# Distance between the U-row and V-row gathers in the expert stage's gpsimd queue

A Trainium2 kernel in raw Bass, reviewed for correctness before it was run.

## The reference

~~~python
import math
import jax, jax.numpy as jnp
from jax import lax
import numpy as np
D_MODEL = 1024
BATCH = 1
SEQ = 512
DEPTH = 1
DEC_BATCH = 8
DEC_SEQ = 4
PAST_LEN = 2048
PAGE_SIZE = 128
HEAD_DIM = 64
EPS = 1e-6
ROPE_THETA = 10000.0
SSM_WIDTH = 512
SSM_GROUP = 16
SSM_GROUPS = SSM_WIDTH // SSM_GROUP
SSM_STATE = 64
DT_MIN = 1e-3
DT_MAX = 1e-1
SWA_Q_HEADS = 4
SWA_KV_HEADS = 2
SWA_REP = SWA_Q_HEADS // SWA_KV_HEADS
SWA_WIDTH = SWA_Q_HEADS * HEAD_DIM
SWA_KV_WIDTH = SWA_KV_HEADS * HEAD_DIM
WINDOW = 128
MEM_TOKENS = 256
MEM_HEADS = 4
MEM_WIDTH = MEM_HEADS * HEAD_DIM
MIX_WIDTH = SSM_WIDTH + SWA_WIDTH + MEM_WIDTH
IN_WIDTH = SSM_WIDTH + SWA_WIDTH + 2 * SWA_KV_WIDTH + MEM_WIDTH
SPLITS = (SSM_WIDTH, SSM_WIDTH + SWA_WIDTH, SSM_WIDTH + SWA_WIDTH + SWA_KV_WIDTH,
          SSM_WIDTH + SWA_WIDTH + 2 * SWA_KV_WIDTH)
PEER_HEADS = 8
PEER_KEYS = 128
PEER_EXPERTS = PEER_KEYS * PEER_KEYS
PEER_TOPK = 16
PEER_QDIM = 256
PEER_HALF = PEER_QDIM // 2
PEER_CHUNK = 256
kernel_name = 'hymba_s5_swa_sink_memx_peer_step'
def rms_norm(x, g):
    xf = x.astype(jnp.float32)
    y = xf * lax.rsqrt(jnp.mean(xf * xf, axis=-1, keepdims=True) + EPS)
    return (y * g.astype(jnp.float32)).astype(x.dtype)
def rope(x, pos):
    half = x.shape[-1] // 2
    inv = ROPE_THETA ** (-jnp.arange(half, dtype=jnp.float32) / half)
    ang = pos.astype(jnp.float32)[:, None] * inv[None, :]
    cos = jnp.cos(ang)[:, None, :]
    sin = jnp.sin(ang)[:, None, :]
    xf = x.astype(jnp.float32)
    x1, x2 = xf[..., :half], xf[..., half:]
    return jnp.concatenate([x1 * cos - x2 * sin, x2 * cos + x1 * sin], axis=-1).astype(x.dtype)
def _complex_affine_combine(left, right):
    ar1, ai1, br1, bi1 = left
    ar2, ai2, br2, bi2 = right
    return (ar2 * ar1 - ai2 * ai1, ar2 * ai1 + ai2 * ar1,
            ar2 * br1 - ai2 * bi1 + br2, ar2 * bi1 + ai2 * br1 + bi2)
def s5_mixer(u, s0_re, s0_im, log_dt, a_re, a_im, b_re, b_im, c_re, c_im, d_skip, w_glu, b_glu):
    f32 = jnp.float32
    B, T, _ = u.shape
    uf = u.astype(f32).reshape(B, T, SSM_GROUPS, SSM_GROUP)
    dt = jnp.exp(log_dt.astype(f32))
    ar, ai = a_re.astype(f32), a_im.astype(f32)
    mag = jnp.exp(ar * dt)
    lam_re = mag * jnp.cos(ai * dt)
    lam_im = mag * jnp.sin(ai * dt)
    den = ar * ar + ai * ai
    z_re = ((lam_re - 1.0) * ar + lam_im * ai) / den
    z_im = (lam_im * ar - (lam_re - 1.0) * ai) / den
    br, bi = b_re.astype(f32), b_im.astype(f32)
    bb_re = z_re[..., None] * br - z_im[..., None] * bi
    bb_im = z_re[..., None] * bi + z_im[..., None] * br
    bu_re = jnp.einsum('gnc,btgc->btgn', bb_re, uf)
    bu_im = jnp.einsum('gnc,btgc->btgn', bb_im, uf)
    s0r, s0i = s0_re.astype(f32), s0_im.astype(f32)
    bu_re = bu_re.at[:, 0].add(lam_re * s0r - lam_im * s0i)
    bu_im = bu_im.at[:, 0].add(lam_re * s0i + lam_im * s0r)
    lr = jnp.broadcast_to(lam_re, bu_re.shape)
    li = jnp.broadcast_to(lam_im, bu_im.shape)
    _, _, s_re, s_im = lax.associative_scan(_complex_affine_combine, (lr, li, bu_re, bu_im), axis=1)
    y = (jnp.einsum('gcn,btgn->btgc', c_re.astype(f32), s_re)
         - jnp.einsum('gcn,btgn->btgc', c_im.astype(f32), s_im)
         + d_skip.astype(f32) * uf)
    y = jax.nn.gelu(y.reshape(B, T, SSM_WIDTH), approximate=False)
    y = y * jax.nn.sigmoid(y @ w_glu.astype(f32) + b_glu.astype(f32))
    return y.astype(u.dtype), s_re[:, -1], s_im[:, -1]
def sink_attention(q, k, v, qpos, kpos, sinks):
    s = jnp.einsum('...qkrd,...skd->...krqs', q, k, preferred_element_type=jnp.float32) * HEAD_DIM ** -0.5
    diff = qpos[..., :, None] - kpos[..., None, :]
    valid = (diff >= 0) & (diff < WINDOW) & (kpos[..., None, :] >= 0)
    s = jnp.where(valid[..., None, None, :, :], s, -jnp.inf)
    sk = sinks.astype(jnp.float32).reshape(SWA_KV_HEADS, SWA_REP)[:, :, None, None]
    m = jnp.maximum(jnp.max(s, axis=-1, keepdims=True), sk)
    p = jnp.exp(s - m)
    p = p / (jnp.sum(p, axis=-1, keepdims=True) + jnp.exp(sk - m))
    return jnp.einsum('...krqs,...skd->...qkrd', p.astype(v.dtype), v)
def swa_prompt(q, k, v, sinks):
    B, T = q.shape[0], q.shape[1]
    nb = T // WINDOW
    qb = q.reshape(B, nb, WINDOW, SWA_KV_HEADS, SWA_REP, HEAD_DIM)
    kb = k.reshape(B, nb, WINDOW, SWA_KV_HEADS, HEAD_DIM)
    vb = v.reshape(B, nb, WINDOW, SWA_KV_HEADS, HEAD_DIM)
    padw = ((0, 0), (1, 0), (0, 0), (0, 0), (0, 0))
    kk = jnp.concatenate([jnp.pad(kb, padw)[:, :-1], kb], axis=2)
    vv = jnp.concatenate([jnp.pad(vb, padw)[:, :-1], vb], axis=2)
    pos = jnp.arange(T, dtype=jnp.int32).reshape(nb, WINDOW)
    kpos = jnp.concatenate([pos - WINDOW, pos], axis=1)
    o = sink_attention(qb, kk, vv, pos, kpos, sinks)
    return o.reshape(B, T, SWA_WIDTH)
def memory_kv(mem, mem_norm_g, w_mem_kv, mem_k_norm):
    B, M, _ = mem.shape
    kv = (rms_norm(mem, mem_norm_g) @ w_mem_kv).reshape(B, M, 2, MEM_HEADS, HEAD_DIM)
    return rms_norm(kv[:, :, 0], mem_k_norm), kv[:, :, 1]
def memory_attention(q, k, v):
    s = jnp.einsum('bthd,bmhd->bhtm', q, k, preferred_element_type=jnp.float32) * HEAD_DIM ** -0.5
    p = jax.nn.softmax(s, axis=-1).astype(v.dtype)
    o = jnp.einsum('bhtm,bmhd->bthd', p, v)
    return o.reshape(o.shape[0], o.shape[1], MEM_WIDTH)
def peer_ffn(xn, wq, k1, k2, u_tab, v_tab):
    shp = xn.shape
    x2 = xn.reshape(-1, D_MODEL)
    n = x2.shape[0]
    c = PEER_CHUNK
    pad = (-n) % c
    xp = jnp.pad(x2, ((0, pad), (0, 0))).reshape(-1, c, D_MODEL)
    def block(xc):
        q = (xc @ wq).reshape(c, PEER_HEADS, 2, PEER_HALF)
        s1 = jnp.einsum('chd,kd->chk', q[:, :, 0], k1, preferred_element_type=jnp.float32)
        s2 = jnp.einsum('chd,kd->chk', q[:, :, 1], k2, preferred_element_type=jnp.float32)
        v1, i1 = lax.top_k(s1, PEER_TOPK)
        v2, i2 = lax.top_k(s2, PEER_TOPK)
        cand = (v1[..., :, None] + v2[..., None, :]).reshape(c, PEER_HEADS, PEER_TOPK * PEER_TOPK)
        sc, ci = lax.top_k(cand, PEER_TOPK)
        ia = jnp.take_along_axis(i1, ci // PEER_TOPK, axis=-1)
        ib = jnp.take_along_axis(i2, ci % PEER_TOPK, axis=-1)
        expert = ia * PEER_KEYS + ib
        gate = jax.nn.softmax(sc, axis=-1)
        a = jnp.einsum('chkd,cd->chk', u_tab[expert], xc, preferred_element_type=jnp.float32)
        wgt = (gate * jax.nn.gelu(a, approximate=False)).astype(xc.dtype)
        return jnp.einsum('chk,chkd->cd', wgt, v_tab[expert])
    y = lax.map(block, xp).reshape(-1, D_MODEL)[:n]
    return y.reshape(shp)
def hybrid_layer(x, s0_re, s0_im, win_k, win_v, mem_k, mem_v, start,
                 norm1_g, w_in, log_dt, a_re, a_im, b_re, b_im, c_re, c_im, d_skip, w_glu, b_glu,
                 swa_q_norm, swa_k_norm, swa_sinks, mem_q_norm, w_out, norm2_g,
                 peer_wq, peer_k1, peer_k2, peer_u, peer_v):
    B, T, _ = x.shape
    pos = start + jnp.arange(T, dtype=jnp.int32)
    xn = rms_norm(x, norm1_g)
    u, q, k, v, qm = jnp.split(xn @ w_in, SPLITS, axis=-1)
    o_ssm, s_re, s_im = s5_mixer(u, s0_re, s0_im, log_dt, a_re, a_im, b_re, b_im,
                                 c_re, c_im, d_skip, w_glu, b_glu)
    q = rope(rms_norm(q.reshape(B, T, SWA_Q_HEADS, HEAD_DIM), swa_q_norm), pos)
    k = rope(rms_norm(k.reshape(B, T, SWA_KV_HEADS, HEAD_DIM), swa_k_norm), pos)
    v = v.reshape(B, T, SWA_KV_HEADS, HEAD_DIM)
    q = q.reshape(B, T, SWA_KV_HEADS, SWA_REP, HEAD_DIM)
    w = min(WINDOW, PAST_LEN)
    if win_k is None:
        o_swa = swa_prompt(q, k, v, swa_sinks)
        new_k, new_v = k[:, T - w:], v[:, T - w:]
    else:
        k_all = jnp.concatenate([win_k.astype(k.dtype), k], axis=1)
        v_all = jnp.concatenate([win_v.astype(v.dtype), v], axis=1)
        kpos = jnp.concatenate([start - w + jnp.arange(w, dtype=jnp.int32), pos])
        o_swa = sink_attention(q, k_all, v_all, pos, kpos, swa_sinks).reshape(B, T, SWA_WIDTH)
        new_k, new_v = k_all[:, -w:], v_all[:, -w:]
    qm = rms_norm(qm.reshape(B, T, MEM_HEADS, HEAD_DIM), mem_q_norm)
    o_mem = memory_attention(qm, mem_k.astype(qm.dtype), mem_v.astype(qm.dtype))
    mixed = jnp.concatenate([o_ssm, o_swa.astype(x.dtype), o_mem.astype(x.dtype)], axis=-1)
    x = x + mixed @ w_out
    x = x + peer_ffn(rms_norm(x, norm2_g), peer_wq, peer_k1, peer_k2, peer_u, peer_v)
    return x, s_re, s_im, new_k, new_v
def setup_inputs(seed: int = 0) -> dict:
    key = jax.random.key(seed)
    ks = iter(jax.random.split(key, 48))
    f32 = jnp.float32
    def nrm(shape, scale):
        return scale * jax.random.normal(next(ks), shape, f32)
    def gain(shape):
        return 1.0 + 0.05 * jax.random.normal(next(ks), shape, f32)
    L = DEPTH
    w = min(WINDOW, PAST_LEN)
    G, N, C = SSM_GROUPS, SSM_STATE, SSM_GROUP
    n_idx = jnp.arange(N, dtype=f32)
    return {
        'x_prompt': nrm((BATCH, SEQ, D_MODEL), 1.0),
        'x_sample': nrm((DEC_BATCH, DEC_SEQ, D_MODEL), 1.0),
        'state_ssm_re': nrm((L, DEC_BATCH, G, N), 0.1),
        'state_ssm_im': nrm((L, DEC_BATCH, G, N), 0.1),
        'cache_win_k': nrm((L, DEC_BATCH, w, SWA_KV_HEADS, HEAD_DIM), 1.0),
        'cache_win_v': nrm((L, DEC_BATCH, w, SWA_KV_HEADS, HEAD_DIM), 1.0),
        'cache_mem_k': nrm((L, DEC_BATCH, MEM_TOKENS, MEM_HEADS, HEAD_DIM), 1.0),
        'cache_mem_v': nrm((L, DEC_BATCH, MEM_TOKENS, MEM_HEADS, HEAD_DIM), 1.0),
        'mem_prompt': nrm((BATCH, MEM_TOKENS, D_MODEL), 1.0),
        'norm1_g': gain((L, D_MODEL)),
        'w_in': nrm((L, D_MODEL, IN_WIDTH), D_MODEL ** -0.5),
        'ssm_log_dt': jax.random.uniform(next(ks), (L, G, N), f32, math.log(DT_MIN), math.log(DT_MAX)),
        'ssm_a_re': -0.5 * jnp.exp(0.02 * jax.random.normal(next(ks), (L, G, N), f32)),
        'ssm_a_im': math.pi * n_idx + 0.01 * jax.random.normal(next(ks), (L, G, N), f32),
        'ssm_b_re': nrm((L, G, N, C), C ** -0.5),
        'ssm_b_im': nrm((L, G, N, C), C ** -0.5),
        'ssm_c_re': nrm((L, G, C, N), 0.5),
        'ssm_c_im': nrm((L, G, C, N), 0.5),
        'ssm_d': nrm((L, G, C), 1.0),
        'w_glu': nrm((L, SSM_WIDTH, SSM_WIDTH), SSM_WIDTH ** -0.5),
        'b_glu': nrm((L, SSM_WIDTH), 0.02),
        'swa_q_norm': gain((L, HEAD_DIM)),
        'swa_k_norm': gain((L, HEAD_DIM)),
        'swa_sinks': nrm((L, SWA_Q_HEADS), 0.5),
        'mem_norm_g': gain((L, D_MODEL)),
        'w_mem_kv': nrm((L, D_MODEL, 2 * MEM_WIDTH), D_MODEL ** -0.5),
        'mem_q_norm': gain((L, HEAD_DIM)),
        'mem_k_norm': gain((L, HEAD_DIM)),
        'w_out': nrm((L, MIX_WIDTH, D_MODEL), MIX_WIDTH ** -0.5),
        'norm2_g': gain((L, D_MODEL)),
        'peer_wq': nrm((L, D_MODEL, PEER_HEADS * PEER_QDIM), D_MODEL ** -0.5),
        'peer_k1': nrm((L, PEER_KEYS, PEER_HALF), PEER_HALF ** -0.5),
        'peer_k2': nrm((L, PEER_KEYS, PEER_HALF), PEER_HALF ** -0.5),
        'peer_u': nrm((L, PEER_EXPERTS, D_MODEL), D_MODEL ** -0.5),
        'peer_v': nrm((L, PEER_EXPERTS, D_MODEL), PEER_HEADS ** -0.5),
    }
def reference(x_prompt, x_sample, state_ssm_re, state_ssm_im, cache_win_k, cache_win_v,
              cache_mem_k, cache_mem_v, mem_prompt, norm1_g, w_in, ssm_log_dt, ssm_a_re, ssm_a_im,
              ssm_b_re, ssm_b_im, ssm_c_re, ssm_c_im, ssm_d, w_glu, b_glu, swa_q_norm, swa_k_norm,
              swa_sinks, mem_norm_g, w_mem_kv, mem_q_norm, mem_k_norm, w_out, norm2_g,
              peer_wq, peer_k1, peer_k2, peer_u, peer_v):
    y_p, y_s = x_prompt, x_sample
    p_sr, p_si, p_wk, p_wv, p_mk, p_mv = [], [], [], [], [], []
    s_sr, s_si, s_wk, s_wv = [], [], [], []
    for l in range(DEPTH):
        shared = (norm1_g[l], w_in[l], ssm_log_dt[l], ssm_a_re[l], ssm_a_im[l], ssm_b_re[l],
                  ssm_b_im[l], ssm_c_re[l], ssm_c_im[l], ssm_d[l], w_glu[l], b_glu[l],
                  swa_q_norm[l], swa_k_norm[l], swa_sinks[l], mem_q_norm[l], w_out[l], norm2_g[l],
                  peer_wq[l], peer_k1[l], peer_k2[l], peer_u[l], peer_v[l])
        mk, mv = memory_kv(mem_prompt, mem_norm_g[l], w_mem_kv[l], mem_k_norm[l])
        zeros = jnp.zeros((y_p.shape[0], SSM_GROUPS, SSM_STATE), jnp.float32)
        y_p, sr, si, wk, wv = hybrid_layer(y_p, zeros, zeros, None, None, mk, mv, 0, *shared)
        p_sr.append(sr); p_si.append(si); p_wk.append(wk); p_wv.append(wv)
        p_mk.append(mk); p_mv.append(mv)
        y_s, sr, si, wk, wv = hybrid_layer(y_s, state_ssm_re[l], state_ssm_im[l], cache_win_k[l],
                                           cache_win_v[l], cache_mem_k[l], cache_mem_v[l],
                                           PAST_LEN, *shared)
        s_sr.append(sr); s_si.append(si); s_wk.append(wk); s_wv.append(wv)
    return (y_p, y_s,
            jnp.stack(p_sr), jnp.stack(p_si), jnp.stack(p_wk), jnp.stack(p_wv),
            jnp.stack(p_mk), jnp.stack(p_mv),
            jnp.stack(s_sr), jnp.stack(s_si), jnp.stack(s_wk), jnp.stack(s_wv))
_drawn_inputs = setup_inputs
def setup_inputs(seed=0):
    import zlib
    import numpy as np
    out = dict(_drawn_inputs(seed))
    spreads = {}
    factors = {'ssm_a_re': 18.47,
     'b_glu': 16.62,
     'swa_q_norm': 5.37,
     'swa_sinks': 29.991,
     'mem_q_norm': 6.211}
    for name, (base, spread) in spreads.items():
        noise = np.random.default_rng([zlib.crc32(name.encode()), seed]).standard_normal(out[name].shape)
        drawn = base * np.exp(spread * noise) if base else spread * noise
        out[name] = __import__('jax').numpy.asarray(drawn.astype(out[name].dtype))
    for name, factor in factors.items():
        out[name] = (out[name] * factor).astype(out[name].dtype)
    return out
~~~

## The kernel before

This version passed the check below.

Parts that the change does not touch are left out, as marked.

~~~python
from contextlib import ExitStack
import numpy as np
import concourse.bass as bass
from concourse import mybir
from concourse.alu_op_type import AluOpType as ALU
ACT = mybir.ActivationFunctionType
AX = mybir.AxisListType
F32 = mybir.dt.float32
BF16 = mybir.dt.bfloat16
U32 = mybir.dt.uint32
P = 128
D = 1024
KD = D // P
SEQ, NSEQ, DSEQ = 512, 8, 4
NSMP = NSEQ * DSEQ
T = SEQ + NSMP
NT = 5
ROWS = [P, P, P, P, NSMP]
HD = 64
EPS = 1e-6
WIN = 128
MEM = 256
G, N, C = 32, 64, 16
GP = G // 2
CH = 8
NJ = SEQ // CH
COLS = NJ + NSEQ
ROWH, ROWK = 6, 10
ZW = 768
UW = 512
PH, PK, TOPK = 8, 128, 16
CAND = 80
BIG = 3.0e38
SLOTS = PH * TOPK
# ... lines 35 to 46 left out
class Stage:
# ... lines 48 to 54 left out
    def sb(self, name, shape, dt=F32):
        return self.ctx.enter_context(self.nc.sbuf_tensor(f"sb_{self.name}_{name}", shape, dt, side=self.side))
    def ps(self, name, shape, dt=F32):
        return self.ctx.enter_context(self.nc.psum_tensor(f"sb_{self.name}_{name}", shape, dt))
    def sem(self, name):
        return self.ctx.enter_context(self.nc.semaphore(f"sb_{self.name}_{name}"))
    def block(self):
        return self.nc.Block()
def project(nc, d, K):
    with Stage(nc, "proj") as S:
# ... lines 65 to 73 left out
        NJOB = NT + 2
# ... lines 75 to 259 left out
def attend(nc, d, K):
    with Stage(nc, "att") as S:
# ... lines 262 to 293 left out
        NU = len(units)
# ... lines 295 to 307 left out
        with S.block() as block:
# ... lines 309 to 412 left out
            def _(dve):
                step = Chain(dve, s_v)
                dve.wait_ge(s_in, 64)
                SCALE = float(HD) ** -0.5
                def maxima(n):
# ... lines 418 to 429 left out
                    elif kind == "swin":
                        W = NSEQ * WIN
# ... lines 432 to 509 left out
def ssm(nc, d, K):
    with Stage(nc, "ssm") as S:
# ... lines 512 to 516 left out
        L = S.sb("L", [P, 3, CH + 1, GP])
        Lrev = S.sb("Lrev", [P, 2, CH, GP])
        bb = S.sb("bb", [P, 2, GP, C])
        Q = S.sb("Q", [P, 2, GP, CH + 1, C])
        tmp = S.sb("tmp", [P, 2, GP, CH + 1, C])
        W = S.sb("W", [P, 2, GP, CH, C])
        WT = S.sb("WT", [P, 2, GP, P])
        ZK = S.sb("ZK", [C, G, (CH - 1) * C + P])
        dI = S.sb("dI", [C, G, C])
        MT = S.sb("MT", [P, G, P])
        uch = S.sb("uch", [NJ + 2 * NSEQ, CH, UW])
        U = S.sb("U", [P, G, NJ + 2 * NSEQ])
        V = tmp[:, :, :, :, :].rearrange("p a g t c -> p (a g t c)")[:, 0:2 * GP * (NJ + 2 * NSEQ)]\
# ... lines 530 to 539 left out
        NC = NJ + 2 * NSEQ
# ... lines 541 to 570 left out
        NB = 8
        UB = 6
        ub = [range(i, min(i + UB, G)) for i in range(0, G, UB)]
        VB = 3
# ... lines 575 to 805 left out
                        for ri in range(2):
                            mm = pe.matmul(o, SPv[h, ri, g // 2, :], Q[h, ri, g // 2, 1:CH + 1, :], start=False, stop=(ri == 1))
                    mm.then_inc(s_ym, 1)
def mix(nc, d, K):
    with Stage(nc, "mix", "right") as S:
        wg = S.sb("wg", [P, 4, 512])
        bg = S.sb("bg", [P, 4])
        wo = S.sb("wo", [P, KD, D])
        g2 = S.sb("g2", [P, D])
        yT = S.sb("yT", [P, 4, CH, COLS])
        sg = S.sb("sg", [P, 2, 4, COLS])
        square = S.sb("square", [P, D])
        ss = S.sb("ss", [P, NT])
        pp = S.ps("pp", [P, 2, 2, 512])
        pq = S.ps("pq", [P, 4, 512])
        s_in = S.sem("glu_landed")
        s_wo = S.sem("wout_landed")
        s_yt = S.sem("y_turned")
        s_ye = S.sem("y_out")
        s_gm = S.sem("glu_summed")
        s_sg = S.sem("sigmoids")
        s_gl = S.sem("glu_done")
        s_om = S.sem("out_summed")
        s_h = S.sem("residual")
        s_ss = S.sem("squares")
        s_std = S.sem("std")
        s_xn = S.sem("normed")
        s_v = S.sem("dve_chain")
        with S.block() as block:
            @block.sync
            def _(sp):
                sp.dma_start(wg[:, :, :], d["w_glu"]).then_inc(s_in, 16)
                sp.dma_start(bg[:, :], d["b_glu"]).then_inc(s_in, 16)
                sp.dma_start(g2[:, :], d["g2"]).then_inc(s_in, 16)
                sp.dma_start(wo[:, :, :], d["w_out"]).then_inc(s_wo, 16)
                sp.dma_start(K.wq[:, :, :], d["wq"]).then_inc(K.s_wq, 16)
            @block.tensor
            def _(pe):
                for n in range(8):
                    kc, th = n // 2, n % 2
                    if n >= 4:
                        pe.wait_ge(s_ye, n - 3)
                    for t in range(4):
                        mm = pe.transpose(pq[:, n % 4, t * COLS:(t + 1) * COLS],
                                          K.y[0:COLS, th * 4 + t, kc * P:(kc + 1) * P], K.ident[:COLS, :COLS])
                    mm.then_inc(s_yt, 1)
                pe.wait_ge(s_in, 48)
                pe.wait_ge(s_ye, 8)
                for n in range(8):
                    co, th = n // 2, n % 2
                    if n >= 4:
                        pe.wait_ge(s_sg, n - 3)
                    for kc in range(4):
                        mm = pe.matmul(pq[:, n % 4, 0:4 * COLS], wg[:, kc, co * P:(co + 1) * P],
                                       yT[:, kc, th * 4:(th + 1) * 4, :], start=(kc == 0), stop=(kc == 3))
                    mm.then_inc(s_gm, 1)
                pe.wait_ge(s_wo, 16)
                pe.wait_ge(s_gl, 8)
                for i in range(NT):
                    r = ROWS[i]
                    if i >= 2:
                        pe.wait_ge(s_h, i - 1)
                    for k in range(KD):
                        for c in range(2):
                            mm = pe.matmul(pp[:r, i % 2, c, :], K.mixedT[:, k, i * P:i * P + r], wo[:, k, c * 512:(c + 1) * 512],
                                           start=(k == 0), stop=(k == KD - 1))
                    mm.then_inc(s_om, 1)
            @block.scalar
            def _(act):
                for n in range(8):
                    kc, th = n // 2, n % 2
                    act.wait_ge(s_yt, n + 1)
                    act.activation(yT[:, kc, th * 4:(th + 1) * 4, :], pq[:, n % 4, 0:4 * COLS].rearrange("p (t j) -> p t j", j=COLS),
                                   ACT.Copy).then_inc(s_ye, 1)
                act.wait_ge(s_in, 48)
                for n in range(8):
                    co = n // 2
                    act.wait_ge(s_gm, n + 1)
                    if n >= 2:
                        act.wait_ge(s_gl, n - 1)
                    act.activation(sg[:, n % 2, :, :], pq[:, n % 4, 0:4 * COLS].rearrange("p (t j) -> p t j", j=COLS),
                                   ACT.Sigmoid, bias=bg[:, co:co + 1]).then_inc(s_sg, 1)
                for i in range(NT):
                    r = ROWS[i]
                    act.wait_ge(s_h, i + 1)
                    act.activation(square[:r, :], K.x[:r, i, :], ACT.Square, accum_out=ss[:r, i:i + 1]).then_inc(s_ss, 1)
                    act.wait_ge(s_ss, i + 1)
                    act.activation(ss[:r, i:i + 1], ss[:r, i:i + 1], ACT.Sqrt, bias=K.eps[:r, 0:1], scale=1.0 / D).then_inc(s_std, 1)
            @block.vector
            def _(dve):
                step = Chain(dve, s_v)
                for n in range(8):
                    co, th = n // 2, n % 2
                    dve.wait_ge(s_sg, n + 1)
                    prompt = K.mixedT[:, co, 0:SEQ].rearrange("p (j t) -> p t j", t=CH)[:, th * 4:(th + 1) * 4, :]
                    ins = dve.tensor_tensor(prompt, yT[:, co, th * 4:(th + 1) * 4, 0:NJ], sg[:, n % 2, :, 0:NJ], ALU.mult)
                    if th == 0:
                        smp = K.mixedT[:, co, SEQ:T].rearrange("p (b t) -> p t b", t=DSEQ)
                        ins = dve.tensor_tensor(smp, yT[:, co, 0:DSEQ, NJ:COLS], sg[:, n % 2, :, NJ:COLS], ALU.mult)
                    ins.then_inc(s_gl, 1)
                for i in range(NT):
                    r = ROWS[i]
                    dve.wait_ge(s_om, i + 1)
                    dve.tensor_tensor(K.x[:r, i, :], K.x[:r, i, :], pp[:r, i % 2, :, :].rearrange("p a b -> p (a b)"),
                                      ALU.add).then_inc(s_h, 1)
                    dve.wait_ge(s_std, i + 1)
                    step(dve.reciprocal(ss[:r, i:i + 1], ss[:r, i:i + 1]))
                    dve.scalar_tensor_tensor(K.xn[:r, i, :], K.x[:r, i, :], ss[:r, i:i + 1], g2[:r, :], ALU.mult,
                                             ALU.mult).then_inc(s_xn, 1)
def experts(nc, d, K):
    with Stage(nc, "peer") as S:
        RU, RV, RD = 7, 8, 4
        GRP = TOPK
        order = [4, 0, 1, 2, 3]
        count = [SLOTS // 4 if i == 4 else SLOTS for i in order]
        first = [sum(count[:k]) for k in range(NT + 1)]
        steps = [(k, s) for k in range(NT) for s in range(count[k])]
        NS, NG = len(steps), len(steps) // GRP
        NH2 = 2 * PH
        U = S.sb("U", [P, RU, D])
        V = S.sb("V", [P, RV, D])
        dg = S.sb("dg", [P, RD, P])
        a = S.sb("a", [P, 2, GRP])
        ga = S.sb("ga", [P, 2, GRP])
        wt = S.sb("wt", [P, 2, GRP])
        ident4 = S.sb("ident4", [P, NSMP])
        xs = S.sb("xs", [P, D])
        es = S.sb("es", [P, SLOTS // 4], U32)
        gs = S.sb("gs", [P, SLOTS // 4])
        keys = S.sb("keys", [P, 2, PK])
        xnT = S.sb("xnT", [P, KD, P])
        qT = S.sb("qT", [P, NH2, P])
        iota = S.sb("iota", [P, TOPK], BF16)
        iotaf = S.sb("iotaf", [P, TOPK])
        val = S.sb("val", [P, NH2, TOPK])
        idx = S.sb("idx", [P, NH2, TOPK], U32)
        idxb = S.sb("idxb", [P, NH2, TOPK], BF16)
        left = S.sb("left", [P, 4, PK])
        cand = S.sb("cand", [P, PH, CAND])
        cleft = S.sb("cleft", [P, 4, CAND])
        top = S.sb("top", [P, PH, TOPK])
        pos = S.sb("pos", [P, SLOTS], U32)
        t32 = S.sb("t32", [P, SLOTS], U32)
        f = S.sb("f", [P, 4, SLOTS])
        rcb = S.sb("rcb", [P, 2, SLOTS], BF16)
        hot = S.sb("hot", [P, SLOTS, TOPK], BF16)
        ex = S.sb("ex", [P, PH, TOPK])
        dn = S.sb("dn", [P, PH])
        acc = S.ps("acc", [P, 2, 512])
        pq = S.ps("pq", [P, 2, 512])
        psc = S.ps("psc", [P, 4, 512])
        s_keys = S.sem("keys_landed")
        s_xs = S.sem("sample_rows_spread")
        s_es = S.sem("sample_experts_spread")
        s_gs = S.sem("sample_gates_spread")
        s_xt = S.sem("rows_turned")
        s_xe = S.sem("rows_out")
        s_qm = S.sem("queries_summed")
        s_qe = S.sem("queries_out")
        s_sc = S.sem("scores")
        s_sr = S.sem("scores_read")
        s_df = S.sem("differences")
        s_ex = S.sem("exps")
        s_id = S.sem("experts_known")
        s_gt = S.sem("gates_known")
        s_u = [S.sem(f"u_landed{n}") for n in range(RU)]
        s_v = [S.sem(f"v_landed{n}") for n in range(RV)]
        s_dot = S.sem("dots")
        s_ga = S.sem("gelus")
        s_wt = S.sem("weights")
        s_dg = S.sem("diagonals")
        s_mm = S.sem("summed")
        s_y = S.sem("result")
        s_out = S.sem("stored")
        s_ch = S.sem("dve_chain")
        TURN, QUERY, SCORE = 0, (8, 14, 20, 26), (30, 32, 34, 36)
        TURN_OUT, QUERY_OUT, EXPS = 2, (11, 17, 23, 29), 96
        BEST, SUMS, NUMBERS, GATES, RESULT = (56, 62, 68, 74), 82, 92, 8, 15
        with S.block() as block:
            @block.sync
            def _(sp):
                sp.dma_start(keys[:, :, :], d["keys"]).then_inc(s_keys, 16)
                sp.dma_start(iotaf[:, :], d["iota"]).then_inc(s_keys, 16)
                sp.dma_start(ident4[:, :], d["ident4"]).then_inc(s_keys, 16)
                spread = [(slice(q * NSMP, (q + 1) * NSMP), slice(q * SLOTS // 4, (q + 1) * SLOTS // 4)) for q in range(4)]
                for t, c in spread:
                    sp.dma_start(xs[t, :], K.xn[0:NSMP, 4, :]).then_inc(s_xs, 16)
                sp.wait_ge(s_id, 1)
                for t, c in spread:
                    sp.dma_start(es[t, :], K.expert[0:NSMP, 4, c]).then_inc(s_es, 16)
                sp.wait_ge(s_gt, 1)
                for t, c in spread:
                    sp.dma_start(gs[t, :], K.gate[0:NSMP, 4, c]).then_inc(s_gs, 16)
                for k, i in enumerate(order):
                    sp.wait_ge(s_y, k + 1)
                    dst = d["y_s"] if i == 4 else d["y_p"][i * P:(i + 1) * P, :]
                    sp.dma_start(dst, K.x[:ROWS[i], i, :]).then_inc(s_out, 16)
                sp.wait_ge(s_out, 16 * NT)
            @block.gpsimd
            def _(pool):
                LAG = GRP // 2
                def rows(n):
                    k, s = steps[n]
                    return K.expert[:, order[k], s:s + 1] if k else es[:, s:s + 1]
                pool.wait_ge(s_es, 64)
                for n in range(NS + LAG):
                    if n < NS:
                        k, s = steps[n]
                        if k and s == 0:
                            pool.wait_ge(s_id, k + 1)
                        if n >= RU:
                            pool.wait_ge(s_dot, n - RU + 1)
                        pool.indirect_dma_start(U[:, n % RU, :], None, d["peer_u"],
                                                bass.IndirectOffsetOnAxis(ap=rows(n), axis=0)).then_inc(s_u[n % RU], 16)
                    m = n - LAG
                    if m >= 0:
                        if m >= RV:
                            pool.wait_ge(s_mm, m - RV + 1)
                        pool.indirect_dma_start(V[:, m % RV, :], None, d["peer_v"],
                                                bass.IndirectOffsetOnAxis(ap=rows(m), axis=0)).then_inc(s_v[m % RV], 16)
            @block.vector
            def _(dve):
                step = Chain(dve, s_ch)
                tt, ts = dve.tensor_tensor, dve.tensor_scalar
                def best(k, b):
                    r = ROWS[order[k]]
                    n = 4 * k + b
                    dve.wait_ge(s_sc, n + 1)
                    hh = [b * 4 + m for m in range(4)]
                    sc = [psc[:r, b, m * P:(m + 1) * P] for m in range(4)]
                    for m in range(4):
                        ins = dve.max(val[:r, hh[m], 0:8], sc[m])
                    step(ins)
                    for m in range(4):
                        dve.max_index(idx[:r, hh[m], 0:8], val[:r, hh[m], 0:8], sc[m])
                        ins = dve.match_replace(left[:r, m, :], val[:r, hh[m], 0:8], sc[m], -BIG)
                    ins.then_inc(s_sr, 1)
                    dve.wait_ge(s_sr, n + 1)
                    for m in range(4):
                        ins = dve.max(val[:r, hh[m], 8:16], left[:r, m, :])
                    step(ins)
                    for m in range(4):
                        ins = dve.max_index(idx[:r, hh[m], 8:16], val[:r, hh[m], 8:16], left[:r, m, :])
                    step(ins)
                def sums(k):
                    r = ROWS[order[k]]
                    v = val[:r, :, :].rearrange("p (h e) k -> p h e k", e=2)
                    v1, v2 = v[:, :, 0, :], v[:, :, 1, :]
                    tt(cand[:r, :, 0:16], v2, v1[:, :, 0:1].broadcast_to([r, PH, 16]), ALU.add)
                    tt(cand[:r, :, 16:72].rearrange("p h (a b) -> p h a b", b=8), widen(v1[:, :, 1:8], 3, 8),
                       widen(v2[:, :, 0:8], 2, 7), ALU.add)
                    tt(cand[:r, :, 72:80], v1[:, :, 8:16], v2[:, :, 0:1].broadcast_to([r, PH, 8]), ALU.add)
                    step(dve.tensor_copy(idxb[:r, :, :], idx[:r, :, :]))
                    p8 = pos[:r, :].rearrange("p (h k) -> p h k", k=TOPK)
                    for b in range(2):
                        hs = range(b * 4, b * 4 + 4)
                        for h in hs:
                            ins = dve.max(top[:r, h, 0:8], cand[:r, h, :])
                        step(ins)
                        for h in hs:
                            dve.max_index(p8[:, h, 0:8], top[:r, h, 0:8], cand[:r, h, :])
                            ins = dve.match_replace(cleft[:r, h % 4, :], top[:r, h, 0:8], cand[:r, h, :], -BIG)
                        step(ins)
                        for h in hs:
                            ins = dve.max(top[:r, h, 8:16], cleft[:r, h % 4, :])
                        step(ins)
                        for h in hs:
                            ins = dve.max_index(p8[:, h, 8:16], top[:r, h, 8:16], cleft[:r, h % 4, :])
                        step(ins)
                    tt(ex[:r, :, :], top[:r, :, :], top[:r, :, 0:1].broadcast_to([r, PH, TOPK]), ALU.subtract).then_inc(s_df, 1)
                def numbers(k):
                    i = order[k]
                    r = ROWS[i]
                    F = [f[:r, n, :] for n in range(4)]
                    dve.tensor_copy(F[0], pos[:r, :])
                    step(ts(t32[:r, :], pos[:r, :], 56.0, None, ALU.add))
                    step(ts(t32[:r, :], t32[:r, :], 3, None, ALU.logical_shift_right))
                    step(dve.tensor_copy(F[1], t32[:r, :]))
                    step(ts(F[1], F[1], -8.0, 0.0, ALU.add, ALU.max))
                    step(dve.scalar_tensor_tensor(F[1], F[0], -64.0, F[1], ALU.add, ALU.max))
                    ts(F[2], F[1], 1.0, 8.0, ALU.min, ALU.mult)
                    step(dve.scalar_tensor_tensor(F[3], F[1], -8.0, F[0], ALU.mult, ALU.add))
                    step(tt(F[3], F[3], F[2], ALU.subtract))
                    dve.tensor_copy(rcb[:r, 0, :], F[1])
                    step(ts(rcb[:r, 1, :], F[3], 0.0, None, ALU.max))
                    ib = idxb[:r, :, :].rearrange("p (h e) k -> p h e k", e=2)
                    for e in range(2):
                        step(tt(hot[:r, :, :], widen(rcb[:r, e, :], 2, TOPK), widen(iota[:r, :], 1, SLOTS), ALU.is_equal))
                        h4 = hot[:r, :, :].rearrange("p (h k) j -> p h k j", k=TOPK)
                        step(tt(h4, h4, widen(ib[:, :, e, :], 2, TOPK), ALU.mult))
                        step(dve.tensor_reduce(F[e], hot[:r, :, :], AX.X, ALU.add))
                    dve.scalar_tensor_tensor(K.expert[:r, i, :], F[0], float(PK), F[1], ALU.mult, ALU.add).then_inc(s_id, 1)
                def gates(k):
                    i = order[k]
                    r = ROWS[i]
                    dve.wait_ge(s_ex, k + 1)
                    step(dve.tensor_reduce(dn[:r, :], ex[:r, :, :], AX.X, ALU.add))
                    step(dve.reciprocal(dn[:r, :], dn[:r, :]))
                    tt(K.gate[:r, i, :].rearrange("p (h k) -> p h k", k=TOPK), ex[:r, :, :], widen(dn[:r, :], 2, TOPK),
                       ALU.mult).then_inc(s_gt, 1)
                def weights(g):
                    k, s = steps[g * GRP]
                    if s == 0:
                        if k:
                            dve.wait_ge(s_gt, k + 1)
                        else:
                            dve.wait_ge(s_gs, 64)
                    gate = K.gate[:, order[k], s:s + GRP] if k else gs[:, s:s + GRP]
                    dve.wait_ge(s_ga, g + 1)
                    if g >= 2:
                        dve.wait_ge(s_dg, GRP * (g - 1))
                    tt(wt[:, g % 2, :], ga[:, g % 2, :], gate, ALU.mult).then_inc(s_wt, 1)
                def result(k):
                    i = order[k]
                    r = ROWS[i]
                    dve.wait_ge(s_mm, first[k + 1])
                    tt(K.x[:r, i, :], K.x[:r, i, :], acc[:r, :, :].rearrange("p a b -> p (a b)"), ALU.add).then_inc(s_y, 1)
                dve.wait_ge(s_keys, 48)
                step(dve.tensor_copy(iota[:, :], iotaf[:, :]))
                for b in range(4):
                    best(0, b)
                sums(0)
                numbers(0)
                gates(0)
                dve.wait_ge(s_xs, 64)
                for n in range(NS):
                    k, s = steps[n]
                    g = n // GRP
                    if n % GRP == 0 and g >= 2:
                        dve.wait_ge(s_ga, g - 1)
                    if n % GRP == 1 and g >= 1:
                        weights(g - 1)
                    if k and s == GATES:
                        gates(k)
                    if k and s == RESULT:
                        result(k - 1)
                    if k + 1 < NT:
                        at = (2, 6, 10, 14) if k == 0 else BEST
                        if s in at:
                            best(k + 1, at.index(s))
                        if s == (20 if k == 0 else SUMS):
                            sums(k + 1)
                        if s == (24 if k == 0 else NUMBERS):
                            numbers(k + 1)
                    dve.wait_ge(s_u[n % RU], 16 * (n // RU + 1))
                    x = K.xn[:, order[k], :] if k else xs[:, :]
                    dve.tensor_tensor_reduce(U[:, n % RU, :], U[:, n % RU, :], x, 1.0, 0.0, ALU.mult, ALU.add,
                                             a[:, g % 2, n % GRP:n % GRP + 1]).then_inc(s_dot, 1)
                weights(NG - 1)
                result(NT - 1)
            @block.scalar
            def _(act):
                def turned_out(k):
                    r = ROWS[order[k]]
                    act.wait_ge(s_xt, k + 1)
                    act.activation(xnT[:, :, 0:r], pq[:, :, :].rearrange("p a (b t) -> p (a b) t", t=P)[:, :, 0:r],
                                   ACT.Copy).then_inc(s_xe, 1)
                def queries_out(k, b):
                    r = ROWS[order[k]]
                    act.wait_ge(s_qm, 4 * k + b + 1)
                    act.activation(qT[:, 4 * b:4 * b + 4, 0:r], pq[:, b % 2, :].rearrange("p (m t) -> p m t", t=P)[:, :, 0:r],
                                   ACT.Copy).then_inc(s_qe, 1)
                def exps(k):
                    r = ROWS[order[k]]
                    act.wait_ge(s_df, k + 1)
                    act.activation(ex[:r, :, :], ex[:r, :, :], ACT.Exp).then_inc(s_ex, 1)
                for k in range(2):
                    turned_out(k)
                    for b in range(4):
                        queries_out(k, b)
                exps(0)
                for n in range(NS):
                    k, s = steps[n]
                    g = n // GRP
                    if s == (GRP if k == 0 else EXPS) and k + 1 < NT:
                        exps(k + 1)
                    if k and k + 1 < NT:
                        if s == TURN_OUT:
                            turned_out(k + 1)
                        if s in QUERY_OUT:
                            queries_out(k + 1, QUERY_OUT.index(s))
                    if n % GRP == 0:
                        act.wait_ge(s_dot, GRP * (g + 1))
                        if g >= 2:
                            act.wait_ge(s_wt, g - 1)
                        act.activation(ga[:, g % 2, :], a[:, g % 2, :], ACT.Gelu).then_inc(s_ga, 1)
                        act.wait_ge(s_wt, g + 1)
                    if n >= RD:
                        act.wait_ge(s_mm, n - RD + 1)
                    dst, src = (dg[:, n % RD, :], K.ident[:, :]) if k else (dg[:, n % RD, 0:NSMP], ident4[:, :])
                    act.activation(dst, src, ACT.Copy, scale=wt[:, g % 2, n % GRP:n % GRP + 1]).then_inc(s_dg, 1)
            @block.tensor
            def _(pe):
                def turn(k):
                    i = order[k]
                    r = ROWS[i]
                    if k:
                        pe.wait_ge(s_qe, 4 * k)
                    for c in range(KD):
                        mm = pe.transpose(pq[:, c // 4, (c % 4) * P:(c % 4) * P + r], K.xn[:r, i, c * P:(c + 1) * P], K.ident[:r, :r])
                    mm.then_inc(s_xt, 1)
# ... lines 1207 to 1255 left out
def build(nc, d):
    K = Kept()
# ... lines 1258 to 1279 left out
def constants():
    half = HD // 2
    inv = (10000.0 ** (-np.arange(half, dtype=np.float32) / half)).astype(np.float32)
    pos = np.concatenate([np.arange(SEQ), np.tile(2048 + np.arange(DSEQ), NSEQ)]).astype(np.float32)
# ... lines 1284 to 1297 left out
    return {
# ... lines 1299 to 1302 left out
        "iota": np.tile(np.arange(TOPK, dtype=np.float32), (P, 1)),
        "ident": np.eye(P, dtype=np.float32),
        "ident4": np.tile(np.eye(NSMP, dtype=np.float32), (4, 1)),
    }
def layouts(i):
    A = {k: np.asarray(v) for k, v in i.items()}
# ... lines 1309 to 1322 left out
    gains = np.concatenate([np.tile(A["swa_q_norm"], (4, 1)), np.tile(A["swa_k_norm"], (2, 1)),
                            np.tile(A["mem_q_norm"], (4, 1)), np.tile(A["mem_k_norm"], (4, 1))])
# ... lines 1325 to 1356 left out
OUTS = {
# ... lines 1358 to 1361 left out
def program(nc, arrays):
    d = {k: nc.dram_tensor(k, v.shape, mybir.dt.from_np(v.dtype), kind="ExternalInput").ap() for k, v in arrays.items()}
    for k, shape in OUTS.items():
        d[k] = nc.dram_tensor("out_" + k, shape, F32, kind="ExternalOutput").ap()
    d["u_scratch"] = nc.dram_tensor("u_scratch", (T, UW), F32, kind="Internal").ap()
# ... lines 1367 to 1386 left out
~~~

## The change

The expert stage streams one row of `peer_u` and one row of `peer_v` per step through two small rings, both filled by indirect DMAs issued from gpsimd. A V row is needed only after its group of 16 dots has gone through the gelu, the gating and the diagonal build. The change therefore issues V gathers one and a half groups behind the U gathers instead of half a group. The queue then spends less time waiting for V slots to be released and can keep U rows arriving ahead of the dots.

~~~diff
--- before.py
+++ after.py
@@ -1002,9 +1002,9 @@
                     sp.dma_start(dst, K.x[:ROWS[i], i, :]).then_inc(s_out, 16)
                 sp.wait_ge(s_out, 16 * NT)
             @block.gpsimd
             def _(pool):
-                LAG = GRP // 2
+                LAG = GRP + GRP // 2
                 def rows(n):
                     k, s = steps[n]
                     return K.expert[:, order[k], s:s + 1] if k else es[:, s:s + 1]
                 pool.wait_ge(s_es, 64)
~~~

## The check

The check is the build for the chip, then a run in the instruction-level simulator with its race detector on. The run must end, and the outputs must be finite and agree with the reference within bounds. The ways it can end:

A. it passes
B. a data race: two accesses to the same memory (SBUF, PSUM or DRAM) that nothing orders, a PSUM bank conflict among them
C. a semaphore race: a wait that different increments can meet, or an increment or clear that is not ordered with a wait and can change what the wait sees
D. deadlock or hang: instructions wait on each other for ever, whether the build finds the cycle, the simulator stops, or the run times out
E. NaN or inf turns up in an output or on the way
F. wrong values: finite, but they differ from the reference by more than the check allows
G. a read of memory that was never written or still holds another tile's data, or an access out of bounds
H. the build refuses the kernel: no space, an operand or instruction that the hardware rules do not allow, or a check of the builder such as low-precision accumulation
I. the chip stops the program with an error

## The review, before the run

Only gpsimd's issue order changes. Trip `n` issues U gather `n`, then V gather `m = n - 24` (formerly `n - 8`). All waits on this queue block what follows them. The real question is whether any other engine needs a V row before gpsimd can reach it.

**Memory ordering, checked safe**
- U ring: slot `n % 7` is refilled after `pool.wait_ge(s_dot, n - RU + 1)`. The dot itself waits `s_u[n % RU]` at `16 * (n // RU + 1)`.
- V ring: slot `m % 8` is refilled after `pool.wait_ge(s_mm, m - RV + 1)`. One landing semaphore per slot keeps the counts unambiguous.
- Index columns: `es` is written once, and `K.expert` has a separate area per tile. Reading an index 24 trips late is harmless. V gather `m` follows U gather `m`, so the `s_id` wait still covers it.
- Tail: the loop runs to `NS + LAG`, so all 544 V rows are issued.
- Shapes, dtypes, arithmetic and PSUM use do not change.

**How far V can get**

With D dots finished, U gather `n` needs `s_dot >= n - 6`, so the last U issued is D + 6. The last V issued is then at most D + 6 - 24 = D - 18. The PE lines are left out, but the V-slot wait and `first[k + 1]` in `result` both imply one `s_mm` increment per step, made after that step's V row lands. So `s_mm` is at most D - 17.

**Who waits on `s_mm`, directly or through others**
- Start: V 0 follows U 24, which needs 18 dots. Dot 17 comes after `weights(0)`, which needs 16 dots, the gelu and the spread gates (`s_gs`), but no matmul. Safe.
- Gelu of group g: scalar first finishes diagonal 16g-1, which needs `s_mm >= 16g - 4`. V 16g-5 follows U 16g+19, which needs 16g+13 dots. DVE can do 16g+17 dots before `weights(g)` blocks it. Safe.
- `weights(g)` also needs `s_dg >= 16*(g-1)`, which is weaker. Safe.
- V-slot wait: matmul `n - 32` must finish before U gather `n + 1`. Its weights are made by dot `n - 16` at the latest. Safe.
- `best(2, 0)` at step 88: V reaches 70, past the PE score step at 62. Safe.
- `gates(1)` at step 40 needs `exps(1)`, which scalar reaches once `s_mm >= 12`. V has reached 22. Safe.

**The place of least trust: `result(k - 1)` in the DVE loop**

It runs when `s == RESULT`, with `RESULT` = 15, before that step's dot, and blocks on `dve.wait_ge(s_mm, first[k + 1])` for the previous tile. `count[0]` is 32, so the first call is at k = 1, s = 15, step 47, and `result(0)` needs `s_mm >= 32`.

Dots 0 to 46 are done, so `s_dot` is 47. U gathers go up to 53. U gather 54 waits for `s_dot >= 48`. The last V issued is 53 - 24 = 29, so `s_mm` stops at 30. V 30 and V 31 stand behind U 54 and U 55 in the gpsimd queue.

The cycle closes:
- DVE waits for matmuls 30 and 31.
- PE waits for V 30.
- gpsimd waits for dot 47 before U 54.
- Dot 47 stands behind the DVE wait.

No other engine can break it, since `s_dot` is raised only by DVE. Nothing earlier stops the run, because the checks above carry the dots through 46.

In general the call at step n0 needs V n0-16 while U stops at n0+6, so the lag may be at most 22. The old lag of 8 left V at 45 at this point, well past 31. With 24 the queue falls two rows short. A larger `RU` or a later `RESULT` would have to accompany this lag.

Chances: A 3%, B 1%, C 1%, D 93%, E 0.5%, F 0.5%, G 0.5%, H 0.4%, I 0.1%.

Forecast: D

## The result

The version deadlocked.

~~~text
DeadlockException: Deadlock detected!
simulate(): machine quiescent with 16 timeline(s) still parked — deadlock:
  core 0 I-10757: parked on DeviceAcquire { device: Engine { engine: PE, component: WAIT_STAGE }, role: OTHER, parts: DeviceParts { mask: 65535, mode: 0 } }
  core 0 I-10757: parked on SemWait { wait: SyncWait { sync_type: semaphore, id: 209, ant_name: Some("sb_peer_v_landed6"), wait_mode: sem_ge_imm, wait_value: Some(64), wait_reg: None }, receive_overhead_ns: 29 }
  core 0 I-10758: parked on DeviceAcquire { device: Engine { engine: PE, component: WAIT_STAGE }, role: OTHER, parts: DeviceParts { mask: 65535, mode: 0 } }
  core 0 I-10760: parked on DeviceAcquire { device: Engine { engine: PE, component: WAIT_STAGE }, role: OTHER, parts: DeviceParts { mask: 65535, mode: 0 } }
  core 0 I-13388: parked on DeviceAcquire { device: Engine { engine: DVE, component: WAIT_STAGE }, role: OTHER, parts: DeviceParts { mask: 65535, mode: 0 } }
  core 0 I-2473: parked on SemWait { wait: SyncWait { sync_type: semaphore, id: 216, ant_name: Some("sb_peer_result"), wait_mode: sem_ge_imm, wait_value: Some(1), wait_reg: None }, receive_overhead_ns: 0 }
  core 0 I-2810: parked on SemWait { wait: SyncWait { sync_type: semaphore, id: 211, ant_name: Some("sb_peer_dots"), wait_mode: sem_ge_imm, wait_value: Some(48), wait_reg: None }, receive_overhead_ns: 8 }
  core 0 I-7318: parked on SemWait { wait: SyncWait { sync_type: semaphore, id: 215, ant_name: Some("sb_peer_summed"), wait_mode: sem_ge_imm, wait_value: Some(32), wait_reg: None }, receive_overhead_ns: 7 }
  core 0 I-7320: parked on DeviceAcquire { device: Engine { engine: DVE, component: WAIT_STAGE }, role: OTHER, parts: DeviceParts { mask: 65535, mode: 0 } }
  core 0 I-7322: parked on DeviceAcquire { device: Engine { engine: DVE, component: WAIT_STAGE }, role: OTHER, parts: DeviceParts { mask: 65535, mode: 0 } }
  core 0 I-9121: parked on SemWait { wait: SyncWait { sync_type: semaphore, id: 211, ant_name: Some("sb_peer_dots"), wait_mode: sem_ge_imm, wait_value: Some(48), wait_reg: None }, receive_overhead_ns: 4 }
  Core 0: DVE waits for PE, PE waits for PL, PL waits for DVE.
  Core 0: DVE is stuck at I-7318 (TensorTensor, kernel.py:1122): sb_peer_summed (Sem215) is 30 and must be >= 32. PE I-10758 (Matmult, kernel.py:1251) would add 1, but comes 1 instruction after I-10757, where PE is stuck; 513 more instructions would add to it.
[cut]
~~~

## The repair

A later version passed the same check. Against the failing version:

~~~diff
--- before.py
+++ after.py
@@ -974,19 +974,19 @@
         s_ga = S.sem("gelus")
         s_wt = S.sem("weights")
         s_dg = S.sem("diagonals")
         s_mm = S.sem("summed")
         s_y = S.sem("result")
         s_out = S.sem("stored")
         s_ch = S.sem("dve_chain")
         TURN, QUERY, SCORE = 0, (8, 14, 20, 26), (30, 32, 34, 36)
         TURN_OUT, QUERY_OUT, EXPS = 2, (11, 17, 23, 29), 96
-        BEST, SUMS, NUMBERS, GATES, RESULT = (56, 62, 68, 74), 82, 92, 8, 15
+        BEST, SUMS, NUMBERS, GATES, RESULT = (56, 62, 68, 74), 82, 92, 8, 30
         with S.block() as block:
             @block.sync
             def _(sp):
                 sp.dma_start(keys[:, :, :], d["keys"]).then_inc(s_keys, 16)
                 sp.dma_start(iotaf[:, :], d["iota"]).then_inc(s_keys, 16)
                 sp.dma_start(ident4[:, :], d["ident4"]).then_inc(s_keys, 16)
                 spread = [(slice(q * NSMP, (q + 1) * NSMP), slice(q * SLOTS // 4, (q + 1) * SLOTS // 4)) for q in range(4)]
                 for t, c in spread:
                     sp.dma_start(xs[t, :], K.xn[0:NSMP, 4, :]).then_inc(s_xs, 16)
~~~

## Why

The fault lies between two lines: `LAG = GRP + GRP // 2`, which makes the lag 24 instead of 8, and `RESULT = 15`, which did not move with it.

Three places, one on each engine:

- **Vector.** In trip 47 (k = 1, s = 15, since `count[0]` is 32) `result(k - 1)` comes before that trip's dot. Inside it, `dve.wait_ge(s_mm, first[k + 1])` asks for 32. Dot 47, which would raise `s_dot` from 47 to 48, stands behind that wait.
- **Gpsimd.** In trip 54 the wait for U row 54, `pool.wait_ge(s_dot, n - RU + 1)`, asks for 48. V row 54 - 24 = 30 is issued later in the same trip, and V 31 one trip after.
- **PE.** The wait for V row 30 stands before the instruction that would raise `s_mm` to 31.

So vector waits for PE, PE waits for a row gpsimd has not issued, and gpsimd waits for dot 47, which vector holds back.

The message agrees number by number.

- `sb_peer_summed (Sem215) is 30 and must be >= 32` is `result(0)`.
- `sb_peer_v_landed6` with `wait_value: Some(64)` is slot 6 on its fourth filling. 30 % 8 is 6 and 16 * (30 // 8 + 1) is 64, so it is V row 30.
- `sb_peer_dots` at 48 appears twice. One matches gpsimd's U 54. The other matches scalar's `act.wait_ge(s_dot, GRP * (g + 1))` at g = 2. Scalar is a bystander: diagonals 30 and 31 belong to group 1, and reaching the g = 2 wait means they have been issued.
- `sb_peer_result` at 1 fits the store in the sync queue, also a bystander.
- 30 increments done, one pending and `513 more` make 544, which is 32 + 4 * 128: one per step.

The repair changes one value, `RESULT` from 15 to 30, and keeps the lag at 24. The first call now falls in trip 62, after dots 0 to 61. By the dot count alone, U rows can go to 68 and V rows to 44. V 31 goes out in trip 55, whose U row needs only 49 dots. Matmuls 30 and 31 can finish, `s_mm` reaches 32, and the wait is met. For later tiles the V bound from the dot count at the call is `first[k] + 12`, while `first[k] - 1` is needed.

This is a cure, not a silencing. No wait or count was weakened; the wait was moved, together with the addition it guards, behind the dots that feed it. The other numbers on that line (`BEST`, `SUMS`, `NUMBERS`, `GATES`) are unchanged and have no part in the fault.

By the same arithmetic, `RESULT` must be at least 17 with this lag (not run). There is also an upper limit if PE waits for the result before reusing `acc`; those PE lines are left out above. Then at s = 33 `weights` would need a gelu that scalar reaches only after matmuls of the new tile, so 32 would be the last value that this wait allows (not run). Putting the lag back to 8 restores the version that passed.

The evidence does not settle whether the larger lag gains any time, or whether any value of `RESULT` other than 30 works with this lag.

## On a chip

It should hang on a chip too: the cycle follows from the waits and issue order written in the code, and no timing can let one of the three engines past its wait. "Debugging Trainium Hangs" gives an unsatisfiable set of semaphore waits as a cause of kernel hangs, which end in an execute timeout; no chip run is shown.

## The review in hindsight

The review was right, in the letter and in the numbers. The deciding step was turning the lag into a bound on the V rows and holding it against each wait on `s_mm`: "The last V issued is 53 - 24 = 29, so `s_mm` stops at 30." The tool printed that 30, the 32 it must reach and the 48 dots. Walking the waits before step 47 first also mattered, because it showed this one is met first. The review named a later `RESULT` as one of two ways out, and that is the repair that passed.

One figure is loose: "The old lag of 8 left V at 45 at this point". That counts only the U wait. V 45 must also pass `pool.wait_ge(s_mm, m - RV + 1)`, which asks for 38. At step 47 `s_mm` cannot exceed 32, because the weights of group 2 are made at step 49. V therefore stopped at 39 at the latest. That is still past 31, so the conclusion stands.

## What to carry to other kernels

When one in-order queue feeds two rings, the later stream can go no further than the earlier stream's waits allow. After changing the distance between them, recompute how far the later stream can get at every wait that depends on it. Look first at waits placed at fixed trip numbers in another engine's loop: here lag and ring size allowed `RESULT` = 15 only up to a lag of 22. Such a cycle can be cured by moving the wait, together with the work it guards, behind the work that feeds it, as the passing version did, without dropping any wait. Then check what else waits for the moved work, since that sets how late it may go.
